# A change to a kernel

A Trainium2 kernel in raw Bass. Each change is traced through the code before it is run; then its result is given, and at the end why.

## The inputs

From the reference program:

~~~python
D_MODEL = 1024
BATCH = 1
SEQ = 512
DEPTH = 2
N_EVEN = (DEPTH + 1) // 2
N_ODD = DEPTH // 2
D_FF = 2816
MIX_WIDTH = D_MODEL
HALF = MIX_WIDTH // 2
CONV_WIDTH = 4
RG_WIDTH = HALF
RG_BLOCKS = 8
RG_BLK = RG_WIDTH // RG_BLOCKS
RG_C = 8.0
ML_HEADS = 4
ML_DH = HALF // ML_HEADS
ML_CHUNK = 64
ML_NORM_EPS = 1e-6
RK_WIDTH = HALF
RK_HEADS = 8
RK_DH = RK_WIDTH // RK_HEADS
RK_DECAY_LORA = 32
RK_A_LORA = 32
RK_G_LORA = 64
RK_NORM_EPS = 64e-5
GLA_HEADS = 4
GLA_DK = 64
GLA_DV = HALF // GLA_HEADS
GLA_GATE_LORA = 16
GLA_TAU = 16.0
GLA_CHUNK = 64
GLA_NORM_EPS = 1e-5
DEEPNORM_ALPHA = (2.0 * DEPTH) ** 0.25
DEEPNORM_BETA = (8.0 * DEPTH) ** -0.25
LN_EPS = 1e-5
EVEN_SIZES = (RG_WIDTH, RG_WIDTH, 2 * HALF, HALF, HALF, 2 * ML_HEADS)
EVEN_IN = sum(EVEN_SIZES)
RK_SIZES = (RK_WIDTH, RK_WIDTH, RK_WIDTH, RK_DECAY_LORA, RK_A_LORA, RK_G_LORA)
RK_IN = sum(RK_SIZES)
GLA_SIZES = (GLA_HEADS * GLA_DK, GLA_HEADS * GLA_DK, HALF, GLA_GATE_LORA, HALF)
GRID_W = 64
NA_KH = 8
def setup_inputs(seed=0):
    out = dict(first_inputs(seed))
    for name, value in second_inputs(seed + 1).items():
        if name != "x":
            out[name + "_2"] = value
    return out
def setup_inputs(seed=0):
    import zlib
    import numpy as np
    out = dict(_drawn_inputs(seed))
    spreads = {}
    factors = {'mem_norm_g_2': 2.716}
    for name, (base, spread) in spreads.items():
        noise = np.random.default_rng([zlib.crc32(name.encode()), seed]).standard_normal(out[name].shape)
        drawn = base * np.exp(spread * noise) if base else spread * noise
        out[name] = __import__('jax').numpy.asarray(drawn.astype(out[name].dtype))
    for name, factor in factors.items():
        out[name] = (out[name] * factor).astype(out[name].dtype)
    return out
~~~

## The kernel

This version passes the check below. Parts that the changes do not touch are left out, as marked.

~~~python
from contextlib import ExitStack, nullcontext
import numpy as np
import concourse.bass as bass
from concourse import mybir
from dataclasses import dataclass
F32 = mybir.dt.float32
F32R = mybir.dt.float32r
ALU = mybir.AluOpType
ACT = mybir.ActivationFunctionType
AX_X = mybir.AxisListType.X
P = 128
S = 512
D = 1024
KT = D // P
DEPTH = 2
DFF = 2816
FT = DFF // P
FH = FT // 2
CHUNK = 2 * KT * P
LOG_EXP = "natural_log_exp_and_others"
ALPHA = (2.0 * DEPTH) ** 0.25
LN_EPS = 1e-5
PRIME = 4
def stream_plan():
    plan = []
# ... lines 26 to 34 left out
class Signal:
    def __init__(self, sem, base=PRIME):
        self.sem, self.base = sem, base
    def at(self, n):
        return self.base + n
# ... lines 40 to 43 left out
    return w.reshape(KT, P, n, P).transpose(2, 1, 0, 3)
def tiles_out(w):
# ... lines 46 to 52 stand in the diff
    n = tiles.shape[0] // 2
    return tiles.reshape(n, 2, P, KT, P).transpose(0, 2, 1, 3, 4).reshape(n, P, CHUNK)
# ... lines 55 to 59 left out
def lay_out_weights(i):
    plan = stream_plan()
    out = np.zeros((len(plan), P, CHUNK), np.float32)
    at = 0
# ... lines 64 to 114 left out
    at, out = 0, {}
# ... lines 116 to 124 left out
        at = start[name]
# ... lines 126 to 135 left out
class Boundary:
    layer: int
    which: int
    scale: float
    banks: tuple
    used: tuple
    acc: object
# ... lines 143 to 148 stand in the diff
    def add(self, ins):
        self.n += 1
        ins.then_inc(self.sig.sem, 1)
        return self.n
    def wait(self, n=None):
        self.eng.wait_ge(self.sig.sem, self.sig.at(self.n if n is None else n))
# ... lines 155 to 174 left out
def program(nc, t):
    plan = stream_plan()
# ... lines 177 to 179 left out
    with ctx:
        def sb(name, shape, dt=F32, scope=ctx):
            return scope.enter_context(nc.sbuf_tensor(name, shape, dt))
# ... lines 183 to 187 left out
        raw = sb("raw", [P, 2, CHUNK])
        w_hi = sb("w_hi", [P, 2, CHUNK], F32R)
        w_lo = sb("w_lo", [P, 2, CHUNK], F32R)
        X = sb("X", [P, KT, S])
# ... lines 192 to 199 left out
        bank = [ctx.enter_context(nc.psum_tensor(f"bank{b}", [P, S], F32)) for b in range(8)]
# ... lines 201 to 203 left out
        raw_loaded = [ctx.enter_context(nc.semaphore(f"raw_loaded{s}")) for s in range(2)]
# ... lines 205 to 209 left out
        hi_ready, lo_ready, chunk_used = signal("hi_ready"), signal("lo_ready"), signal("chunk_used")
        psum_ready = signal("psum_ready")
        part_ready, part_free = signal("part_ready"), signal("part_free")
# ... lines 213 to 216 left out
        zsum_ready, mean_ready, centred = signal("zsum_ready"), signal("mean_ready"), signal("centred")
        lead_scaled, lead_shifted, var_ready = signal("lead_scaled"), signal("lead_shifted"), signal("var_ready")
        square_ready, square_used, scale_ready = signal("square_ready"), signal("square_used"), signal("scale_ready")
        scaled, x_ready, split_ready = signal("scaled"), signal("x_ready"), signal("split_ready")
        act_ready, product_ready, rounded = signal("act_ready"), signal("product_ready"), signal("rounded")
        rest_ready, z_ready = signal("rest_ready"), signal("z_ready")
# ... lines 223 to 240 left out
        def end_stage(**counts):
            for name, n in counts.items():
                signals[name].advance(n)
            stage_no[0] += 1
# ... lines 245 to 250 left out
        def split_hi(act, n0, i, u, size):
# ... lines 252 to 255 left out
        def split_lo(dve, n0, i, u, size):
            c, s = i * 2 + (n0 + u), (n0 + u) % 2
            dve.wait_ge(hi_ready.sem, c + (PRIME + 1))
            dve.tensor_tensor(w_lo[:, s, 0:size], raw[:, s, 0:size], w_hi[:, s, 0:size].bitcast(F32),
                              ALU.subtract).then_inc(lo_ready.sem, 1)
        def for_chunks(eng, n, body, unroll=2, peel=2):
# ... lines 262 to 270 left out
        def ahead(step, eng, n0, n, k):
            def body(i, u):
                if isinstance(i, int):
                    c = n0 + 2 * i + u + k
                    if c < n_chunks:
                        step(eng, c - c % 2, 0, c % 2, plan[c][1])
# ... lines 277 to 288 stand in the diff
            for _ in range(n):
                pe.matmul(bank[b][:, :], const["identity"], X[:, 0, :], start=True, stop=True)
        def x_parts():
            return (lambda k: x_hi[:, k, :]), (lambda k: x_lo[:, k, :])
        with nc.Block() as block:
            @block.sync
            def _(sp):
                for sig in signals.values():
                    sp.sem_inc(sig.sem, PRIME)
# ... lines 298 to 316 left out
        def stage_block(joined=False):
            if not joined:
                blocks.close()
                open_block[0] = blocks.enter_context(nc.Block())
            return nullcontext(open_block[0])
# ... lines 322 to 329 stand in the diff
                x = X[:, k, halves[t]]
                dve.tensor_tensor(x, x, bank[7 - t][:, 0:HS], ALU.subtract).then_inc(lead_shifted.sem, 1)
            def scale(t, k):
                x = X[:, k, halves[t]]
                dve.wait_ge(lead_shifted.sem, lead_shifted.at(t * KT + k + 1))
                dve.scalar_tensor_tensor(out=x, in0=x, scalar=col("ln_g", (nb.layer * 3 + nb.which) * KT + k),
                                         in1=stats[:, 0, halves[t]], op0=ALU.mult, op1=ALU.mult).then_inc(lead_scaled.sem, 1)
            for t in range(2):
                half_variance(dve, nb, t)
                centre(t, 0)
                for k in range(KT):
                    if k + 1 < KT:
                        centre(t, k + 1)
                    if k == 0:
                        dve.wait_ge(half_rstd[nb.p].sem, half_rstd[nb.p].at(2 * t + 2))
# ... lines 345 to 360 stand in the diff
                    bias = col("ln_b", (nb.layer * 3 + nb.which) * KT + k)
                    act.wait_ge(lead_scaled.sem, lead_scaled.at(q + 1))
                    act.activation(x_hi[:, k, halves[t]], x, ACT.Identity, bias=bias).then_inc(x_ready.sem, 1)
                    act.activation(x, x, ACT.Identity, bias=bias).then_inc(rounded.sem, 1)
# ... lines 365 to 378 stand in the diff
            act.activation(X[:, k, :], X[:, k, :], ACT.Identity, bias=col("ln_b", n), scale=col("ln_g", n))\
                .then_inc(x_ready.sem, 1)
            act.wait_ge(x_ready.sem, x_ready.at(k + 1))
# ... lines 382 to 388 stand in the diff
                pool.tensor_tensor(x_lo[:, k, t], X[:, k, t], x_hi[:, k, t].bitcast(F32),
                                   ALU.subtract).then_inc(split_ready.sem, 1)
        def lead_tensor(pe, n0):
            nb = norm[0]
            pe.wait_ge(lo_ready.sem, PRIME + n0 + 1)
            for t in range(2):
                xt, yt = (lambda k: x_hi[:, k, halves[t]]), (lambda k: x_lo[:, k, halves[t]])
# ... lines 396 to 412 stand in the diff
                act.wait_ge(x_loaded[k], 16)
                act.activation(x_hi[:, k, :], X[:, k, :], ACT.Copy).then_inc(rounded.sem, 1)
        def whole_lead_pool(pool):
            for k in range(KT):
                pool.wait_ge(rounded.sem, rounded.at(k + 1))
                pool.tensor_tensor(x_lo[:, k, :], X[:, k, :], x_hi[:, k, :].bitcast(F32),
                                   ALU.subtract).then_inc(split_ready.sem, 1)
        def whole_lead_tensor(pe, n0):
            pe.wait_ge(lo_ready.sem, PRIME + n0 + 1)
# ... lines 422 to 426 left out
            mm.then_inc(chunk_used.sem, 1)
        def lead_counts():
# ... lines 429 to 431 left out
            counts = dict(lead_scaled=n, lead_shifted=n, x_ready=n, rounded=n, split_ready=n)
            counts.update({f"{name}{norm[0].p}": c for name, c in LATE.items()})
            counts[f"half_psum{norm[0].p}"] += norm[0].used[0] is None
# ... lines 435 to 444 stand in the diff
            pe.matmul(bank[7][:, :], const["mean_d"], acc, start=True, stop=False)
            pe.wait_ge(square_used.sem, square_used.at(KT - 2))
            pe.matmul(bank[vb][:, :], const["mean_d"], accq, start=True, stop=False)
            pe.wait_ge(centred.sem, centred.at(KT))
            pe.matmul(bank[7][:, :], const["mean_d"], X[:, KT - 1, :], start=False, stop=True)
# ... lines 450 to 465 stand in the diff
            dve.tensor_tensor(stats[:, 0, :], bank[vb][:, :], stats[:, 1, :], ALU.subtract).then_inc(var_ready.sem, 1)
            dve.wait_ge(scale_ready.sem, scale_ready.at(2))
            dve.tensor_tensor(stats[:, 1, :], bank[7][:, :], stats[:, 0, :], ALU.mult)
        def square_scalar(act, k, accq, sq):
            act.wait_ge(centred.sem, centred.at(k + 1))
            if k > 2:
                act.wait_ge(square_used.sem, square_used.at(k - 2))
            act.activation(sq[:, k % 2, :] if k else accq, X[:, k, :], ACT.Square).then_inc(square_ready.sem, 1)
# ... lines 474 to 482 left out
        def half_sums(pe, nb, t):
            b = bank[7 - t]
            if t == 0:
                pe.wait_ge(part_ready.sem, part_ready.at(KT - 3))
                pe.wait_ge(square_used.sem, square_used.at(KT - 3))
            else:
                pe.wait_ge(half_centred[nb.p].sem, half_centred[nb.p].at(4))
            pe.wait_ge(half_part[nb.p].sem, half_part[nb.p].at(2 * t + 2))
            pe.matmul(b[:, 0:HS], const["mean_d"], nb.acc[:, halves[t]], start=True, stop=False, skip_group_check=True)
            pe.matmul(b[:, HS:S], const["mean_d"], nb.accq[:, halves[t]], start=False, stop=False, skip_group_check=True)
        def half_stats(pe, nb, t):
            b = bank[7 - t]
            pe.wait_ge(half_centred[nb.p].sem, half_centred[nb.p].at(2 * t + 2))
            pe.matmul(b[:, 0:HS], const["mean_d"], X[:, KT - 1, halves[t]], start=False, stop=True, skip_group_check=True)
            pe.wait_ge(half_squared[nb.p].sem, half_squared[nb.p].at(2 * t + 2))
            pe.matmul(b[:, HS:S], const["mean_d"], nb.sq[:, 1, halves[t]], start=False, stop=True,
                      skip_group_check=True).then_inc(half_means[nb.p].sem, 1)
        def half_tiles(pe, nb, tiles, hi, lo, first, c=None):
            part = lambda f, t: (lambda k: f(k)[:, halves[t]])
            for v, (s, at, ks) in enumerate(tiles):
                if c is not None:
# ... lines 504 to 524 stand in the diff
            if t == 0:
                dve.wait_ge(half_shifted[nb.p].sem, half_shifted[nb.p].at(v + 1))
                dve.wait_ge(half_psum[nb.p].sem, half_psum[nb.p].at(v + 1))
            elif nb.used[v] is None:
                dve.wait_ge(half_psum[nb.p].sem, half_psum[nb.p].at(3))
            else:
                dve.wait_ge(chunk_used.sem, PRIME + nb.used[v] + 1)
            dve.scalar_tensor_tensor(out=x, in0=bank[nb.banks[v]][:, halves[t]], scalar=nb.scale, in1=x,
                                     op0=ALU.mult, op1=ALU.add).then_inc(half_centred[nb.p].sem, 1)
# ... lines 534 to 544 left out
        def half_part_sum(pool, nb, t):
# ... lines 546 to 549 left out
            acc, accq = nb.acc[:, halves[t]], nb.accq[:, halves[t]]
            pool.tensor_tensor(acc, acc, X[:, KT - 2, halves[t]], ALU.add).then_inc(half_part[nb.p].sem, 1)
            pool.wait_ge(half_squared[nb.p].sem, half_squared[nb.p].at(2 * t + 1))
            pool.tensor_tensor(accq, accq, nb.sq[:, 0, halves[t]], ALU.add).then_inc(half_part[nb.p].sem, 1)
        def half_square(act, nb, t):
            act.wait_ge(half_means[nb.p].sem, half_means[nb.p].at(t + 1))
            act.activation(stats[:, 1, halves[t]], bank[7 - t][:, 0:HS], ACT.Square).then_inc(half_var[nb.p].sem, 1)
        def half_scale(act, nb, t):
            rstd, var, done = stats[:, 0, halves[t]], half_var[nb.p], half_rstd[nb.p]
            act.wait_ge(var.sem, var.at(2 * t + 2))
# ... lines 560 to 567 stand in the diff
            for k in range(1, n):
                pool.wait_ge(centred.sem, centred.at(k + 1))
                pool.wait_ge(part_ready.sem, part_ready.at(k - 1))
                pool.tensor_tensor(acc, acc if k > 1 else X[:, 0, :], X[:, k, :], ALU.add).then_inc(part_ready.sem, 1)
                pool.wait_ge(square_ready.sem, square_ready.at(k + 1))
                pool.wait_ge(square_used.sem, square_used.at(k - 1))
# ... lines 574 to 581 stand in the diff
            n0 = c_next[0]
            n1 = n0 + FT
            c_next[0] = n1 + 2 * KT
            scope = ExitStack()
            with scope:
                nm = f"f{stage_no[0]}_"
                g_hi = sb(nm + "g_hi", [P, FT, S], F32R, scope)
                g_lo = sb(nm + "g_lo", [P, FT, S], F32R, scope)
                silu = sb(nm + "silu", [P, 2, S], F32, scope)
                prod = sb(nm + "prod", [P, 2, S], F32, scope)
                acc, accq, sq, VB = prod[:, 0, :], prod[:, 1, :], silu, 3
                hi, lo = x_parts()
                late = not (l == DEPTH - 1 and which == 2)
# ... lines 595 to 601 stand in the diff
                        for_chunks(sp, FT, ahead(fetch, sp, n0, FT, 2))
                        for_chunks(sp, 2 * KT, ahead(fetch, sp, n1, 2 * KT, 2))
                    @block.tensor
                    def _(pe):
                        def gate_up(i, u):
                            s, j = (n0 + u) % 2, i * 2 + u
                            pe.wait_ge(lo_ready.sem, j + (PRIME + n0 + 1))
# ... lines 609 to 640 left out
                        if not late:
                            for v in range(2):
                                down(BEFORE // 2, v)
                            tail_tensor(pe, acc, accq, sq, VB)
                            return
                        g, h = (lambda k: g_hi[:, k, :]), (lambda k: g_lo[:, k, :])
# ... lines 647 to 655 stand in the diff
                        def rest(i, u):
                            j = i * 2 + u
                            act.wait_ge(chunk_used.sem, j + (PRIME + n0 + 1))
# ... lines 659 to 661 left out
                            act.activation(g_hi[:, j, :], prod[:, u, :], ACT.Copy).then_inc(rounded.sem, 1)
                        def body(i, u):
                            split(i, u)
# ... lines 665 to 671 stand in the diff
                            whole_lead_scalar(act)
                            split(0, 0)
# ... lines 674 to 682 left out
                        for j in range(2 * BEFORE, 2 * KT - late):
                            split2(j // 2, j % 2)
                            if j == 2 * BEFORE:
                                for k in range(BEFORE):
                                    square_scalar(act, k, accq, sq)
                        if not late:
                            for k in range(BEFORE, KT):
                                square_scalar(act, k, accq, sq)
# ... lines 691 to 696 stand in the diff
                    def _(dve):
                        split = ahead(split_lo, dve, n0, FT, 1)
# ... lines 699 to 704 left out
                        def body(i, u):
                            split(i, u)
# ... lines 707 to 713 stand in the diff
                            body(0, 0)
                            body(0, 1)
# ... lines 716 to 721 left out
                        for n in range(BEFORE if late else KT):
                            split2(n, 0)
                            split2(n, 1)
                            dve.wait_ge(chunk_used.sem, PRIME + n1 + 2 * n + 2)
# ... lines 726 to 728 left out
                            return
                        split2(BEFORE, 0)
# ... lines 731 to 738 stand in the diff
                            j = i * 2 + u
                            pool.wait_ge(rounded.sem, rounded.at(lead_tiles + 1) + j)
                            pool.tensor_tensor(g_lo[:, j, :], prod[:, u, :], g_hi[:, j, :].bitcast(F32),
                                               ALU.subtract).then_inc(rest_ready.sem, 1)
# ... lines 743 to 754 left out
        def mixer_out(l):
# ... lines 756 to 758 left out
            scope = ExitStack()
            with scope:
# ... lines 761 to 769 stand in the diff
                        for_chunks(sp, n, ahead(fetch, sp, n0, n, 2), peel=n)
                    @block.tensor
                    def _(pe):
                        for j in range(n):
                            u = j % 2
                            s = (n0 + u) % 2
                            pe.wait_ge(lo_ready.sem, PRIME + n0 + j + 1)
                            pe.wait_ge(z_ready.sem, z_ready.at(2 * j - 2))
                            if j == n - 1:
                                half_tiles(pe, nb, [(s, v * KT * P, range(KT)) for v in range(2)], hi, lo, True)
                                return
# ... lines 781 to 796 stand in the diff
                    def _(dve):
                        split = ahead(split_lo, dve, n0, n, 1)
                        for j in range(n - 1):
                            split(j // 2, j % 2)
                            for v in range(2):
                                if v == 0:
# ... lines 803 to 817 stand in the diff
            c_next[0] = n0 + EVEN_TILES // 2
            with ExitStack() as scope:
                arena = sb("even_arena", [P, 93 * 256], F32, scope)
                rate = sb("rg_rate", [P, 8], F32, scope)
                ucol = sb("ml_ucol", [P, S // P * 4], F32, scope)
                def at(kb, *shape, rows=P):
                    n = int(np.prod(shape))
                    ap = arena[0:rows, kb * 256:kb * 256 + n]
                    return ap.rearrange("p (a b) -> p a b", b=shape[-1])
# ... lines 827 to 834 left out
        def even_project(n0, at, U, QK, O, VT, fr, rate, ucol):
# ... lines 836 to 842 left out
            hi, lo = x_parts()
            GATES, RGG, VV, QKK, OO = 2, 3, 5, 7, 11
            with stage_block(True) as block:
# ... lines 846 to 889 left out
                def _(act):
                    ch = Chain(act, act_chain)
                    split = ahead(split_hi, act, n0, n, 1)
                    def leave(j, out, k, f):
                        act.wait_ge(chunk_used.sem, PRIME + n0 + j + 1)
# ... lines 895 to 897 left out
                    def sigmoids(k):
                        act.wait_ge(psum_ready.sem, psum_ready.at(k + 1))
                        b = 4 + 2 * (k % 2)
                        act.activation(R[:, k, :], bank[b][:, :], ACT.Sigmoid, bias=col("rg_ba", k))
                        act.activation(I[:, k, :], bank[b + 1][:, :], ACT.Sigmoid, bias=col("rg_bx", k)).then_inc(gates_ready.sem, 1)
                    def silu(k):
# ... lines 904 to 910 stand in the diff
                        if j == 0:
# ... lines 912 to 917 left out
                        elif j == GATES:
                            act.wait_ge(chunk_used.sem, PRIME + n0 + j + 1)
# ... lines 920 to 972 left out
                def _(dve):
                    ch = Chain(dve, dve_chain)
                    split = ahead(split_lo, dve, n0, n, 1)
# ... lines 976 to 992 left out
                    def rg_scan(k):
# ... lines 994 to 998 left out
                        dve.wait_ge(bank_free[0].sem, bank_free[0].at(3))
# ... lines 1000 to 1006 stand in the diff
                        if j < GATES:
# ... lines 1008 to 1059 left out
        def mlstm(at, U, QK, O, VT, fr, ucol):
            H4, ST = 4, S // P
            scale = float(P) ** -0.5
# ... lines 1063 to 1065 left out
            sq, rs = at(32, 2, S), at(36, 2, S)
# ... lines 1067 to 1228 left out
            end_stage(psum_ready=H4, score_ready=H4, weight_arg=H4, weight_ready=H4, inflow_ready=ST * H4, floor_ready=H4,
                      masked=ST * H4, attended=H4, gates_ready=H4, decay_ready=2 * H4, h_ready=H4, mean_ready=H4, centred=H4,
                      square_ready=H4, square_used=H4, scale_ready=2 * H4, y_ready=H4, rounded=H4, x_ready=4, rest_ready=H4,
                      dve_chain=2 * H4)
        def odd_mixer(l):
            n0 = c_next[0]
            c_next[0] = n0 + ODD_TILES // 2
            with ExitStack() as scope:
                arena = sb("odd_arena", [P, 99 * 256], F32, scope)
                def at(kb, *shape, rows=P):
                    n = int(np.prod(shape))
                    ap = arena[0:rows, int(kb * 256):int(kb * 256) + n]
                    return ap if len(shape) == 1 else ap.rearrange("p (a b) -> p a b", b=shape[1])
                RK = at(0, 13, S)
# ... lines 1243 to 1249 left out
        def gla(n0, at, RK, one_less, OG, GO, lora, scan_reset):
            n = ODD_TILES // 2
            C, NB, H4 = 64, S // P, 4
            NC = S // C
# ... lines 1254 to 1266 left out
            hi, lo = x_parts()
            dest = [(GQ, 0), (GQ, 1), (GK, 0), (GK, 1)] + [(GV, k) for k in range(4)] + [(GD, None)]
            dest += [(GO, k) for k in range(4)] + [(RK, 12)] + [(RK, k) for k in range(12)]
            with stage_block(True) as block:
                @block.sync
                def _(sp):
                    sp.wait_ge(lead_shifted.sem, lead_shifted.at(KT + 1))
                    sp.dma_start(gB[:, :], t["gla_gB"]).then_inc(loads_done, 16)
# ... lines 1275 to 1281 stand in the diff
                def _(pe):
                    def chunk(i, u):
                        s = (n0 + u) % 2
                        pe.wait_ge(lo_ready.sem, i * 2 + (PRIME + n0 + u + 1))
                        pe.wait_ge(bank_free[u].sem, bank_free[u].at(0) + i)
                        linear(pe, bank[2 * u][:, :], s, 0, range(KT), hi, lo)
                        linear(pe, bank[2 * u + 1][:, :], s, KT * P, range(KT), hi, lo).then_inc(chunk_used.sem, 1)
# ... lines 1289 to 1374 left out
                def _(act):
                    ch = Chain(act, act_chain)
                    split = ahead(split_hi, act, n0, n, 1)
# ... lines 1378 to 1389 left out
                    def copy_v(b):
                        act.wait_ge(vt_psum.sem, vt_psum.at(b + 1))
                        act.activation(VT[:, b, :], bank[(6, 7, 4, 5)[b]][:, :], ACT.Copy).then_inc(vt_ready.sem, 1)
                    def copy_head(h):
# ... lines 1394 to 1400 stand in the diff
                        if j <= 6:
                            leave(j)
                        if j == 5:
                            act.wait_ge(psum_ready.sem, psum_ready.at(1))
# ... lines 1405 to 1435 left out
                def _(dve):
                    ch = Chain(dve, dve_chain)
                    split = ahead(split_lo, dve, n0, n, 1)
# ... lines 1439 to 1445 stand in the diff
                    def shift(j):
                        dve.wait_ge(chunk_used.sem, PRIME + n0 + j + 1)
                        for v in range(2):
# ... lines 1449 to 1454 left out
                            last = dve.scalar_tensor_tensor(
# ... lines 1456 to 1524 left out
        def rwkv(at, RK, one_less, OG, GO, lora, reset):
            C, NB, H8 = 32, S // P, 8
            NC = S // C
# ... lines 1528 to 1532 left out
            last = at(54, 4, NC)
# ... lines 1534 to 1539 left out
        def rwkv_features(at, RK, one_less, KD, BI, BV, last, masks, kappa, lora, reset):
            C = 32
            A, CUM, SQ, CE = at(72, 4, S), at(80, 4, S), at(88, 2, S), at(92, 2, S)
# ... lines 1543 to 1546 left out
            with stage_block() as block:
# ... lines 1548 to 1613 left out
                def _(dve):
                    ch = Chain(dve, dve_chain)
                    def early(k):
                        r, key, sq = RK[:, k, :], RK[:, 4 + k, :], SQ[:, k % 2, :]
# ... lines 1618 to 1671 left out
        def rwkv_solve(at, KD, BI, TT, low, OG, GO):
# ... lines 1673 to 1677 left out
            sq, rs = at(88, 2, S), at(92, 2, S)
# ... lines 1679 to 1767 left out
            end_stage(masked=2 * NB, score_ready=2 * NB, dve_chain=3 + 2 * (C - 1), mean_ready=H4, centred=H4,
                      square_ready=H4, square_used=H4, scale_ready=2 * H4, y_ready=H4, h_ready=H4, rounded=H4, rest_ready=H4)
        def rwkv_chunks(at, RK, KD, BI, TT, last, strict, incl):
# ... lines 1771 to 1783 left out
            with stage_block() as block:
                @block.tensor
                def _(pe):
# ... lines 1787 to 1803 left out
                    def before(b):
# ... lines 1805 to 1852 left out
                    def output(b):
# ... lines 1854 to 1856 left out
                        for h in TURNS:
                            pe.matmul(o(h, slice(0, P)), VT[:, cells(h)], A2[:, h, :], start=h % 4 == 0, stop=False,
                                      skip_group_check=True)
# ... lines 1860 to 2083 left out
        def finish_scalar(act, work, n, b, after=0):
# ... lines 2085 to 2088 left out
        def finish_pool(pool, work, after=0):
# ... lines 2090 to 2094 left out
        def finish_tensor(pe, work, after=0):
# ... lines 2096 to 2236 left out
        def attend(l, Q, KM, VM, o_hi, o_lo, work, factor):
            NP, NG = KT // 2, 12
# ... lines 2239 to 2267 left out
            with ExitStack() as scope:
                VB = sb(f"t{l}_vb", [P, 3, 4, P], F32, scope)
# ... lines 2270 to 2860 left out
        at = 64 * (b % 2)
# ... lines 2862 to 2865 left out
    tile, first = np.arange(4), np.array([0, 8, 24, 32])
# ... lines 2867 to 2872 left out
        at = np.broadcast_to(kr - r + 7, seen.shape), np.where(seen, key - col + 15, 0)
# ... lines 2874 to 2912 left out
~~~

## The check

Each version is built for the chip and then run in the instruction-level simulator with its race detector on. The run must end, and the outputs must be finite and agree with the reference within bounds. A version can fail by a data race, a semaphore race, a deadlock, NaN or inf, wrong values, a read of memory that it has not written, or a refusal by the build. The simulator fills memory that was never written with NaN and refuses most reads of bytes that still belong to an earlier tile.

## Change 1, to the kernel above

~~~diff
--- before.py
+++ after.py
@@ -46,7 +46,7 @@
     return w.reshape(2, FH, P, KT, P).transpose(3, 0, 2, 1, 4).reshape(2 * KT, P, FH * P)
 def last_tiles_together(pieces):
     n = len(pieces)
-    return pieces[[*range(n - 4), n - 4, n - 2, n - 3, n - 1]]
+    return pieces[[*range(n - 4), n - 3, n - 1, n - 4, n - 2]]
 def pad_cols(w, n):
     return np.pad(w, ((0, 0), (0, n - w.shape[1])))
 def pairs(tiles):
@@ -143,6 +143,9 @@
     accq: object
     sq: object
     p: int
+    early: tuple = ()
+    gone: int = 0
+    one_early: bool = False
 class Chain:
     def __init__(self, eng, sig):
         self.eng, self.sig, self.n = eng, sig, 0
@@ -277,12 +280,15 @@
                 else:
                     step(eng, n0 + k, i, u, plan[n0][1])
             return body
+        def wide(g, k):
+            return g[:, k:k + 4, :].rearrange("p a b -> p (a b)")
         def linear(pe, out, s, at, kts, hi, lo, first=True, last=True, group=True):
+            wh, wl = (w_hi[:, s, :], w_lo[:, s, :]) if isinstance(s, int) else s
             for n, k in enumerate(kts):
                 w = slice(at + n * P, at + n * P + P)
-                pe.matmul(out, w_hi[:, s, w], hi(k), start=first and n == 0, stop=False, skip_group_check=not group)
-                pe.matmul(out, w_hi[:, s, w], lo(k), start=False, stop=False, skip_group_check=not group)
-                mm = pe.matmul(out, w_lo[:, s, w], hi(k), start=False, stop=last and n == len(kts) - 1,
+                pe.matmul(out, wh[:, w], hi(k), start=first and n == 0, stop=False, skip_group_check=not group)
+                pe.matmul(out, wh[:, w], lo(k), start=False, stop=False, skip_group_check=not group)
+                mm = pe.matmul(out, wl[:, w], hi(k), start=False, stop=last and n == len(kts) - 1,
                                skip_group_check=not group)
             return mm
         def warm(pe, b, n):
@@ -322,8 +328,20 @@
         norm = [None]
         HS = S // 2
         halves = (slice(0, HS), slice(HS, S))
-        def one_chunk(step, eng, c):
-            step(eng, c - c % 2, 0, c % 2, plan[c][1])
+        def early_hi(act, nb, c, v):
+            act.wait_ge(raw_loaded[c % 2], (c // 2 + 1) * 16)
+            act.wait_ge(chunk_used.sem, PRIME + nb.gone)
+            act.activation(nb.early[v][0], raw[:, c % 2, :], ACT.Copy).then_inc(hi_ready.sem, 1)
+        def early_lo(dve, nb, c, v):
+            dve.wait_ge(hi_ready.sem, PRIME + c + 1)
+            dve.tensor_tensor(nb.early[v][1], raw[:, c % 2, :], nb.early[v][0].bitcast(F32),
+                              ALU.subtract).then_inc(lo_ready.sem, 1)
+        def third_hi(act, c):
+            act.wait_ge(raw_loaded[c % 2], (c // 2 + 1) * 16)
+            act.wait_ge(chunk_used.sem, PRIME + c - 3)
+            act.activation(w_hi[:, c % 2, :], raw[:, c % 2, :], ACT.Copy).then_inc(hi_ready.sem, 1)
+        def third_lo(dve, c):
+            split_lo(dve, c - c % 2, 0, c % 2, CHUNK)
         def lead_vector(dve, n0):
             nb = norm[0]
             def centre(t, k):
@@ -345,16 +363,17 @@
                     scale(t, k)
                     if t == 0 and k == 0:
                         half_residual(dve, nb, 1, 0)
-                    elif t == 0 and k == 1:
-                        one_chunk(split_lo, dve, n0)
+                    elif t == 0 and k == 2 and nb.one_early:
+                        early_lo(dve, nb, n0 + 1, 1)
+                    elif t == 0 and k == 4:
                         half_residual(dve, nb, 1, 1)
-                if t == 0:
-                    one_chunk(split_lo, dve, n0 + 1)
+            third_lo(dve, n0 + 2)
         def lead_scalar(act, n0):
             nb = norm[0]
             half_square(act, nb, 0)
             half_scale(act, nb, 0)
-            one_chunk(split_hi, act, n0)
+            if nb.one_early:
+                early_hi(act, nb, n0 + 1, 1)
             for t in range(2):
                 for k in range(KT):
                     x, q = X[:, k, halves[t]], t * KT + k
@@ -365,14 +384,12 @@
                     if t == 0:
                         if k == 0:
                             square_half(act, nb, 1, 0)
-                        elif k == 2:
+                        elif k == 4:
                             square_half(act, nb, 1, 1)
-                        elif k == 4:
+                        elif k == 7:
                             half_square(act, nb, 1)
-                        elif k == 5:
-                            one_chunk(split_hi, act, n0 + 1)
-                        elif k == 7:
                             half_scale(act, nb, 1)
+            third_hi(act, n0 + 2)
         def lead_gain(act, k):
             n = (norm[0].layer * 3 + norm[0].which) * KT + k
             act.wait_ge(lead_shifted.sem, lead_shifted.at(k + 1))
@@ -382,7 +399,7 @@
         def lead_pool(pool):
             nb = norm[0]
             for q in range(2 * KT):
-                if q == 1:
+                if q == 2:
                     half_part_sum(pool, nb, 1)
                 k, t = q % KT, halves[q // KT]
                 pool.wait_ge(rounded.sem, rounded.at(q + 1))
@@ -396,17 +413,17 @@
                 for k in range(KT):
                     pe.wait_ge(split_ready.sem, split_ready.at(t * KT + k + 1))
                     for v in range(2):
-                        mm = linear(pe, bank[v][:, halves[t]], n0 % 2, (v * KT + k) * P, [k], xt, yt, first=k == 0,
+                        mm = linear(pe, bank[v][:, halves[t]], nb.early[0], (v * KT + k) * P, [k], xt, yt, first=k == 0,
                                     last=k == KT - 1, group=False)
-                    if t == 0 and k == 2:
-                        half_sums(pe, nb, 1)
-                        half_stats(pe, nb, 1)
+                if t == 0:
+                    half_sums(pe, nb, 1)
+                    half_stats(pe, nb, 1)
                 if t == 1:
                     mm.then_inc(chunk_used.sem, 1)
                 else:
                     pe.wait_ge(lo_ready.sem, PRIME + n0 + 2)
                 for v in range(2):
-                    mm = linear(pe, bank[2 + v][:, halves[t]], (n0 + 1) % 2, v * KT * P, range(KT), xt, yt, group=False)
+                    mm = linear(pe, bank[2 + v][:, halves[t]], nb.early[1], v * KT * P, range(KT), xt, yt, group=False)
             mm.then_inc(chunk_used.sem, 1)
         def whole_lead_scalar(act):
             for k in range(KT):
@@ -435,10 +452,10 @@
             return counts
         SHIFT = 4
         BEFORE = 6
-        def shift_tensor(pe, acc):
+        def shift_tensor(pe, acc, shift=SHIFT):
             if norm[0] is None:
                 pe.wait_ge(loads_done, 48)
-            pe.wait_ge(zsum_ready.sem, zsum_ready.at(SHIFT - 1))
+            pe.wait_ge(zsum_ready.sem, zsum_ready.at(shift - 1))
             pe.matmul(bank[6][:, :], const["mean_d"], acc, start=True, stop=True).then_inc(mean_ready.sem, 1)
         def tail_tensor(pe, acc, accq, sq, vb):
             pe.wait_ge(part_ready.sem, part_ready.at(KT - 2))
@@ -450,16 +467,16 @@
             pe.wait_ge(square_ready.sem, square_ready.at(KT))
             pe.matmul(bank[vb][:, :], const["mean_d"], sq[:, (KT - 1) % 2, :], start=False, stop=True)\
                 .then_inc(mean_ready.sem, 1)
-        def centre_vector(dve, n, scale, b):
+        def centre_vector(dve, n, scale, b, before=BEFORE, shift=SHIFT):
             dve.scalar_tensor_tensor(out=X[:, n, :], in0=b[:, :], scalar=scale, in1=X[:, n, :],
                                      op0=ALU.mult, op1=ALU.add).then_inc(z_ready.sem, 1)
-            if n < BEFORE - 1:
+            if n < before - 1:
                 return
-            if n == BEFORE - 1:
+            if n == before - 1:
                 dve.wait_ge(mean_ready.sem, mean_ready.at(1))
-            for k in range(BEFORE) if n == BEFORE - 1 else [n]:
+            for k in range(before) if n == before - 1 else [n]:
                 dve.wait_ge(z_ready.sem, z_ready.at(k + 1))
-                dve.scalar_tensor_tensor(out=X[:, k, :], in0=bank[6][:, :], scalar=-float(KT / SHIFT), in1=X[:, k, :],
+                dve.scalar_tensor_tensor(out=X[:, k, :], in0=bank[6][:, :], scalar=-float(KT / shift), in1=X[:, k, :],
                                          op0=ALU.mult, op1=ALU.add).then_inc(centred.sem, 1)
         def tail_vector(dve, vb):
             dve.wait_ge(var_ready.sem, var_ready.at(1))
@@ -504,21 +521,21 @@
                     pe.wait_ge(lo_ready.sem, PRIME + c + v + 1)
                 linear(pe, bank[nb.banks[v]][:, 0:HS], s, at, ks, part(hi, 0), part(lo, 0), first=first, last=True,
                        group=False).then_inc(half_psum[nb.p].sem, 1)
+            half_sums(pe, nb, 0)
             for v, (s, at, ks) in enumerate(tiles):
                 pe.wait_ge(half_centred[nb.p].sem, half_centred[nb.p].at(v + 1))
-                out, n = bank[nb.banks[v]][:, HS:S], len(ks) // 2 + 2
+                out, n = bank[nb.banks[v]][:, HS:S], 3
                 mm = linear(pe, out, s, at, ks[:n], part(hi, 1), part(lo, 1), first=first, last=False, group=False)
                 if v == 0:
-                    half_sums(pe, nb, 0)
                     half_stats(pe, nb, 0)
                 mm = linear(pe, out, s, at + n * P, ks[n:], part(hi, 1), part(lo, 1), first=False, last=True, group=False)
                 if nb.used[v] is None:
                     mm.then_inc(half_psum[nb.p].sem, 1)
                 else:
                     mm.then_inc(chunk_used.sem, 1)
-        def half_shift(dve, nb):
+        def half_shift(dve, nb, shift=SHIFT):
             for k in (KT - 2, KT - 1):
-                dve.scalar_tensor_tensor(out=X[:, k, :], in0=bank[6][:, :], scalar=-float(KT / SHIFT), in1=X[:, k, :],
+                dve.scalar_tensor_tensor(out=X[:, k, :], in0=bank[6][:, :], scalar=-float(KT / shift), in1=X[:, k, :],
                                          op0=ALU.mult, op1=ALU.add).then_inc(half_shifted[nb.p].sem, 1)
         def half_residual(dve, nb, t, v):
             x = X[:, KT - 2 + v, halves[t]]
@@ -560,8 +577,8 @@
             act.activation(rstd, rstd, ACT.Ln, bias=col("eps_deepnorm")).then_inc(done.sem, 1)
             act.wait_ge(done.sem, done.at(2 * t + 1))
             act.activation(rstd, rstd, ACT.Exp, scale=-0.5).then_inc(done.sem, 1)
-        def sums_pool(pool, acc, accq, sq, n=KT - 1):
-            for k in range(1, SHIFT):
+        def sums_pool(pool, acc, accq, sq, n=KT - 1, shift=SHIFT):
+            for k in range(1, shift):
                 pool.wait_ge(z_ready.sem, z_ready.at(k + 1))
                 pool.wait_ge(zsum_ready.sem, zsum_ready.at(k - 1))
                 pool.tensor_tensor(acc, acc if k > 1 else X[:, 0, :], X[:, k, :], ALU.add).then_inc(zsum_ready.sem, 1)
@@ -574,8 +591,8 @@
                 pool.tensor_tensor(accq, accq, sq[:, k % 2, :], ALU.add).then_inc(square_used.sem, 1)
         NORM = dict(zsum_ready=SHIFT - 1, mean_ready=2, centred=KT, square_ready=KT, square_used=KT - 2, part_ready=KT - 2,
                     var_ready=2, scale_ready=2, z_ready=KT)
-        EARLY = dict(zsum_ready=SHIFT - 1, mean_ready=1, centred=BEFORE, square_ready=BEFORE, square_used=KT - 3,
-                     part_ready=KT - 3, z_ready=BEFORE)
+        EARLY = dict(zsum_ready=SHIFT - 1, mean_ready=1, centred=KT - 2, square_ready=KT - 2, square_used=KT - 3,
+                     part_ready=KT - 3, z_ready=KT - 2)
         LATE = dict(half_psum=2, half_shifted=2, half_centred=4, half_squared=4, half_part=4, half_means=2, half_var=4,
                     half_rstd=4)
         def swiglu(l, which):
@@ -595,7 +612,8 @@
                 joined = norm[0] is not None
                 lead_tiles = 2 * KT if joined else KT
                 c6 = n1 + 2 * KT - 4
-                nb = Boundary(l, which, 0.5 / ALPHA, (4, 5), (c6 + 2, c6 + 3), acc, accq, sq, 1 - norm[0].p if joined else 0)
+                nb = Boundary(l, which, 0.5 / ALPHA, (4, 5), (c6 + 2, c6 + 3), acc, accq, sq, 1 - norm[0].p if joined else 0,
+                              tuple((wide(g_hi, k), wide(g_lo, k)) for k in (FH, FH + 4)), c6 + 2, True)
                 with stage_block(joined) as block:
                     @block.sync
                     def _(sp):
@@ -647,9 +665,9 @@
                         for v in range(2):
                             pe.wait_ge(lo_ready.sem, PRIME + c6 + v + 1)
                             pe.wait_ge(z_ready.sem, z_ready.at(BEFORE - 1 + v))
-                            linear(pe, bank[4 + v][:, :], (c6 + v) % 2, 0, range(0, FH), g, h, last=False, group=False)\
+                            linear(pe, bank[4 + v][:, :], (c6 + v) % 2, 0, range(FH, FT), g, h, last=False, group=False)\
                                 .then_inc(chunk_used.sem, 1)
-                        half_tiles(pe, nb, [((c6 + v) % 2, 0, range(FH, FT)) for v in range(2)], g, h, False, c6 + 2)
+                        half_tiles(pe, nb, [((c6 + v) % 2, 0, range(0, FH)) for v in range(2)], g, h, False, c6 + 2)
                     @block.scalar
                     def _(act):
                         split = ahead(split_hi, act, n0, FT, 1)
@@ -665,7 +683,6 @@
                             rest(i, u)
                         if joined:
                             lead_scalar(act, n0)
-                            split(0, 1)
                             rest(0, 0)
                             rest(0, 1)
                         else:
@@ -691,6 +708,7 @@
                             tail_scalar(act)
                             return
                         act.preload_act_table_set(LOG_EXP)
+                        early_hi(act, nb, n1 + 2 * KT, 0)
                         for v in range(2):
                             square_half(act, nb, 0, v)
                     @block.vector
@@ -707,7 +725,6 @@
                             rest(i, u)
                         if joined:
                             lead_vector(dve, n0)
-                            split(0, 1)
                             rest(0, 0)
                             rest(0, 1)
                         else:
@@ -731,8 +748,9 @@
                         half_shift(dve, nb)
                         split2(BEFORE, 1)
                         split2(BEFORE + 1, 0)
-                        for v in range(2):
-                            half_residual(dve, nb, 0, v)
+                        half_residual(dve, nb, 0, 0)
+                        early_lo(dve, nb, n1 + 2 * KT, 0)
+                        half_residual(dve, nb, 0, 1)
                     @block.gpsimd
                     def _(pool):
                         def body(i, u):
@@ -761,9 +779,14 @@
                 nm = f"o{stage_no[0]}_"
                 sq = sb(nm + "sq", [P, 2, S], F32, scope)
                 sums = sb(nm + "sums", [P, 2, S], F32, scope)
+                sb(nm + "below", [P, 14 * 256], F32, scope)
+                early_his = sb(nm + "early_hi", [P, 2, CHUNK], F32R, scope)
+                sb(nm + "between", [P, 28 * 256], F32, scope)
+                early_los = sb(nm + "early_lo", [P, 2, CHUNK], F32R, scope)
+                early = tuple((early_his[:, v, :], early_los[:, v, :]) for v in range(2))
                 acc, accq = sums[:, 0, :], sums[:, 1, :]
                 hi, lo = x_parts()
-                nb = Boundary(l, 1, 1.0 / ALPHA, (2, 3), (None, n0 + n - 1), acc, accq, sq, 1 - norm[0].p)
+                nb = Boundary(l, 1, 1.0 / ALPHA, (2, 3), (None, n0 + n - 1), acc, accq, sq, 1 - norm[0].p, early, n0)
                 with stage_block() as block:
                     @block.sync
                     def _(sp):
@@ -781,16 +804,18 @@
                             linear(pe, bank[2 * u][:, :], s, 0, range(KT), hi, lo).then_inc(psum_ready.sem, 1)
                             linear(pe, bank[2 * u + 1][:, :], s, KT * P, range(KT), hi, lo)\
                                 .then_inc(chunk_used.sem, 1)
-                            if 2 * j + 2 == BEFORE:
-                                shift_tensor(pe, acc)
+                            if j == 1:
+                                shift_tensor(pe, acc, 2)
                     @block.scalar
                     def _(act):
                         split = ahead(split_hi, act, n0, n, 1)
                         for j in range(n - 1):
                             split(j // 2, j % 2)
                         act.preload_act_table_set(LOG_EXP)
-                        for k in range(BEFORE):
+                        for k in range(KT - 2):
                             square_scalar(act, k, accq, sq)
+                            if k >= KT - 4:
+                                early_hi(act, nb, n0 + n + k - KT + 4, k - KT + 4)
                         for v in range(2):
                             square_half(act, nb, 0, v)
                     @block.vector
@@ -803,15 +828,17 @@
                                     dve.wait_ge(psum_ready.sem, psum_ready.at(j + 1))
                                 else:
                                     dve.wait_ge(chunk_used.sem, PRIME + n0 + j + 1)
-                                centre_vector(dve, 2 * j + v, 1.0 / ALPHA, bank[2 * (j % 2) + v])
-                        half_shift(dve, nb)
+                                centre_vector(dve, 2 * j + v, 1.0 / ALPHA, bank[2 * (j % 2) + v], 4, 2)
+                        half_shift(dve, nb, 2)
+                        for v in range(2):
+                            early_lo(dve, nb, n0 + n + v, v)
                         for v in range(2):
                             half_residual(dve, nb, 0, v)
                     @block.gpsimd
                     def _(pool):
-                        sums_pool(pool, acc, accq, sq, KT - 2)
+                        sums_pool(pool, acc, accq, sq, KT - 2, 2)
                         half_part_sum(pool, nb, 0)
-            end_stage(psum_ready=n - 1, **EARLY)
+            end_stage(psum_ready=n - 1, **{**EARLY, "zsum_ready": 1})
             norm[0] = nb
         def even_mixer(l):
             n0 = c_next[0]
@@ -904,7 +931,6 @@
                         act.wait_ge(qk_ready.sem, qk_ready.at(k + 1))
                         act.activation(QK[:, k, :], QK[:, k, :], ACT.Silu)
                     lead_scalar(act, n0)
-                    split(0, 1)
                     for j in range(n):
                         if j > 1:
                             split(j // 2, j % 2)
@@ -1000,7 +1026,6 @@
                         ch.wait()
                         dve.tensor_tensor(U[:, k, :], U[:, k, :], RG[:, k, :], ALU.mult).then_inc(y_ready.sem, 1)
                     lead_vector(dve, n0)
-                    split(0, 1)
                     for j in range(n):
                         if j > 1:
                             split(j // 2, j % 2)
@@ -1275,7 +1300,7 @@
                     sp.dma_start(reset[:, :], t["masks"][:, S:2 * S]).then_inc(loads_done, 16)
                     sp.dma_start(mask[:, :], t["masks"][:, 2 * S + 2 * P:2 * S + 3 * P]).then_inc(loads_done, 16)
                     for_chunks(sp, n, ahead(fetch, sp, n0, n, 2))
-                    sp.wait_ge(lead_shifted.sem, lead_shifted.at(2 * KT))
+                    sp.wait_ge(lead_shifted.sem, lead_scaled.at(2 * KT))
                     sp.dma_start(lora[:, :], t["rk_lora"]).then_inc(loads_done, 16)
                     sp.dma_start(scan_reset[:, :], t["masks"][:, 0:S]).then_inc(loads_done, 16)
                 @block.tensor
@@ -1394,7 +1419,6 @@
                         act.wait_ge(attended.sem, attended.at(h + 1))
                         act.activation(OG[:, h, :], bank[4 + h][:, :], ACT.Copy)
                     lead_scalar(act, n0)
-                    split(0, 1)
                     for j in range(n):
                         if j > 1:
                             split(j // 2, j % 2)
@@ -1439,7 +1463,6 @@
                     mu = cols[:, col_at["rk_mu"]:col_at["rk_mu"] + 13]
                     ka = cols[:, col_at["rk_k_a"]:col_at["rk_k_a"] + 4]
                     lead_vector(dve, n0)
-                    split(0, 1)
                     ch.add(dve.tensor_scalar(one_less[:, 0:13], mu, -1.0, 1.0, ALU.mult, ALU.add))
                     ch.add(dve.tensor_scalar(one_less[:, 13:17], ka, -1.0, 1.0, ALU.mult, ALU.add))
                     ch.wait()
~~~

### Trace

1. Hunks in order.
- `last_tiles_together`: last four chunks become n-3, n-1, n-4, n-2.
- `Boundary` gains `early`, `gone`, `one_early`.
- `wide`; `linear` accepts a pair of APs as `s`.
- `early_hi/lo` and `third_hi/lo` replace `one_chunk`.
- `lead_vector/scalar/pool/tensor` are reordered; the lead weights come from `nb.early`.
- `shift` and `before` become parameters.
- `half_tiles`: `half_sums` moves up, n = 3.
- `EARLY` is written with KT - 2.
- swiglu: down halves swapped, `early` placed in `g_hi`/`g_lo` rows 11..18.
- `mixer_out`: new SBUF tensors, shift 2, before 4, both early chunks made there.
- even and gla: `split(0, 1)` removed; one SP wait uses `lead_scaled.at`.

2. Weight order. The transpose giving `2 * KT` pieces makes the index 2*kt + half. The last four are (6,0),(6,1),(7,0),(7,1), and the new order is (6,1),(7,1),(6,0),(7,0). swiglu now multiplies chunks c6, c6+1 with `range(FH, FT)` and c6+2, c6+3 with `range(0, FH)`. These agree. Which layers call the function is left out, and so is `down` for the non-late stage.

3. Shapes. `wide(g_hi, 11)` is rows 11..14, 4*512 = 2048 elements, equal to CHUNK = 2*8*128. `wide(g_hi, 15)` ends at row 18 < 22. ACT Copy writes F32R in SBUF and DVE subtracts SBUF operands; both are legal. In `linear`, `(n0 + u) % 2` is a Python int, so the int branch keeps its meaning.

4. Who still reads rows 11..18 when `early_hi` writes? It waits `PRIME + nb.gone`, with gone = c6+2, so chunks up to c6+1 are used. The remaining chunks read rows 0..10 only. `early_lo` waits on that `early_hi`, which orders the g_lo overwrite. Closed by `act.wait_ge(chunk_used.sem, PRIME + nb.gone)`.

5. Chunk flow at the end of a late swiglu. c6 = n1+12. DVE `split2(BEFORE, 1)` gives n1+14 and `split2(BEFORE + 1, 0)` gives n1+15, both before the residuals. SP looks ahead by 2, so it fetches n1+16 and n1+17; the body of `fetch` is left out, but its slot frees with n1+14 and n1+15. ACT waits raw n1+16 and chunk c6+1, then the squares. DVE residual 0 does not wait on `early_hi`; `early_lo` does. No cycle there.

6. Does `half_sums(pe, nb, 0)` before the second loop block? It waits half_part 2, which needs half_centred 1 and half_squared 1. Those need half_psum 1, already signalled by the first loop. `half_squared` follows `early_hi` on ACT, whose chunk_used wait is satisfied by PE work before `half_tiles`. Residual (0,1) needs half_psum 2, also signalled. It progresses. Bank 7 opens with start=True on columns 0:HS, then start=False on HS:S in the same bank; by the Trainium skill's has_written rule the cleared bits make the second overwrite, and neither group clears the other later. With n = 3, ks[3:] continues at `at + n * P`, for 11 tiles or for 8.

7. Lead, one_early case. ACT: half_square(0), half_scale(0), `early_hi(n0+1)`, then k = 0..7. DVE makes residual (1,0) at k=0, `early_lo` at k=2, residual (1,1) at k=4. ACT squares at k=0 and k=4, after writing its own rounded k. Pool at q=2 waits half_centred 3 and half_squared 3, from k=0 work. PE consumes split_ready 1..8, then `half_sums(1)` (half_centred 4, half_part 4) and `half_stats(1)`. ACT waits half_means 2 only at k=7, after its rounded increment for k=7. DVE half_variance(1) follows its t=0 loop; `half_scale(1)` waits on it. No wait points backward.

8. Banks in the lead. After mixer_out the residual operands are banks 2 and 3; PE writes `bank[2 + v]` only after `half_sums(1)` waited half_centred 4, so DVE has finished reading them. Bank 6 gets sums only after half_shift, which precedes the residuals.

9. `third_hi(act, n0 + 2)`: n0 and n0+1 no longer use w_hi, so the slot's last reader is chunk n0-2. Its use count is PRIME + n0 - 1 = `PRIME + c - 3`. Exact. The raw slot needs lo_ready of n0, made early. DVE `third_lo` waits hi n0+3, reached once ACT ends its lead, and DVE has already issued all lead_scaled increments. The removed `split(0, 1)` produced chunk n0+2, so none is lost or doubled; j=2 goes on with n0+3.

10. mixer_out, n = 4. z 0,1 come at j=0; Pool makes one zsum; PE at j=1 waits `zsum_ready.at(1)` and gives the mean. DVE at n=3 waits for that mean and centres 0..3, then 4 and 5. PE j=2 waits z_ready 2, j=3 waits z_ready 4. The scalar -8/2 = -4 matches a sum of two tiles, and `half_shift(dve, nb, 2)` matches it. The later exact mean subtraction removes the difference of shift. Counts: zsum 1, overridden in `end_stage`; centred 6, z 6, psum 3. `early_hi` takes n0+4 after k=4 and n0+5 after k=5; DVE has split up to n0+3, so the fetches can run.

11. Layout. mixer_out: sq 0-4 KiB, sums 4-8, below 8-22, early_hi 22-38, between 38-66, early_lo 66-82. The next swiglu has g_hi at 0-44 and g_lo at 44-88, so the early weights lie under rows 11..18 there, written at j=11 and later, after the lead. The 82 KiB total is below the 96 of swiglu.

12. In the even and odd arenas the same ranges 22-38 and 66-82 stay live through the lead. RK covers 0-26, and its overlapping row 12 leaves only at j=6, row 11 later. The offsets of GQ, GK, gB, lora, U and the rest are left out; a leave(0) over 30-38 or 74-82 would race PE's t=1 reads. mlstm's scratch at 32-40 fits a region otherwise unused in the projection, but the printed lines do not settle this.

13. `sp.wait_ge(lead_shifted.sem, lead_scaled.at(2 * KT))`: is the value wrong? `at` is base + n, and `lead_counts` advances lead_scaled and lead_shifted by the same n; both start at PRIME. No printed `end_stage` advances only one. The number equals the old one, so the mismatched name has no effect. acc and sq are already read by PE before the first t=1 shift.

14. Weighing. Order, counts and banks close. The riskiest new access is ACT's write of early weights into g rows, closed by the `nb.gone` wait; the unseen arena offsets remain the residual risk. The forecast is that the version passes.

Verdict before the run: it passes the check (chance of passing: 80 in 100).

### Result

The version passed the check. It also gave the right result on a Trainium2 chip.

## Why change 1 passed

A near version deadlocked:

~~~text
DeadlockException: Deadlock detected!
simulate(): machine quiescent with 41 timeline(s) still parked — deadlock:
  core 0 I-1372: parked on SemWait { wait: SyncWait { sync_type: semaphore, id: 139, ant_name: Some("lead_shifted"), wait_mode: sem_ge_imm, wait_value: Some(13), wait_reg: None }, receive_overhead_ns: 0 }
  core 0 I-1461: parked on SemWait { wait: SyncWait { sync_type: semaphore, id: 146, ant_name: Some("split_ready"), wait_mode: sem_ge_imm, wait_value: Some(20), wait_reg: None }, receive_overhead_ns: 29 }
[cut]
~~~

From that version to this one:

~~~diff
--- before.py
+++ after.py
@@ -387,7 +387,6 @@
                         elif k == 4:
                             square_half(act, nb, 1, 1)
-                        elif k == 6:
+                        elif k == 7:
                             half_square(act, nb, 1)
-                        elif k == 7:
                             half_scale(act, nb, 1)
             third_hi(act, n0 + 2)
~~~

The tightest place is ACT's wait for the second half's means inside the t = 0 loop of `lead_scalar`. `half_square(act, nb, 1)` waits `half_means[nb.p].at(2)`. PE gives that in `half_stats(pe, nb, 1)`, which `lead_tensor` now reaches only after its whole k loop, where the last wait is `split_ready.at(8)`. Pool's eighth split waits `rounded.at(8)`, which ACT issues in its own k = 7 body. The wait must therefore stand after that increment. `elif k == 7:` puts it there: the `rounded` increment precedes the `if t == 0:` block.

The near version had `elif k == 6:`. ACT then waits for means before issuing k = 7; Pool lacks the eighth rounded tile, PE lacks the eighth split, and the means never come. The message fits: `split_ready` is parked at 20, which is likely `at(8)` on a base of PRIME plus the 8 splits of a whole lead, 4 + 8 + 8. `lead_shifted` at 13 equals 4 + KT + 1, likely a waiter on the first t = 1 shift, which hangs behind the same means. The cut message does not name ACT's own wait.

The rule comes from the code: an in-order engine may not wait on a chain that needs its own later increment.

The trace in hindsight. The forecast was right. Step 7 decided it: "ACT waits half_means 2 only at k=7, after its rounded increment for k=7" is exactly the order that the near version broke. Steps 2, 5 and 12 touched left-out lines: `down`, the body of `fetch`, and the arena offsets. The open doubt of step 12, a `leave(0)` over 30-38 or 74-82 KiB while PE still reads `nb.early[1]`, was not settled from the printed lines; the simulator's race detector found no such race, and the chip run gave the right result.

To carry over. When a matmul group that feeds a statistic moves behind a whole loop on PE, trace which engines supply that loop's last wait, and check that the engine waiting for the statistic has already issued its last increment for the loop.
